# A change to a kernel

A Trainium2 kernel in Tile. Each change is traced through the code before it is run; then its result is given, and at the end why.

## The inputs

From the reference program:

~~~python
D_MODEL = 2048
BATCH = 1
SEQ = 256
DEPTH = 1
CHUNK = 64
Q_BLOCK = 128
NORM_EPS = 1e-6
ROPE_THETA = 10000.0
MASK_VALUE = -1e30
HG_HEADS = 4
HG_DK = 128
HG_DV = 128
HG_WIDTH = HG_HEADS * HG_DV
SB_HEADS = 6
SB_DH = 128
SB_WIDTH = SB_HEADS * SB_DH
MLA_HEADS = 6
MLA_NOPE = 128
MLA_ROPE = 64
MLA_V = 128
MLA_Q_RANK = 512
MLA_KV_RANK = 256
MLA_WIDTH = MLA_HEADS * MLA_V
MIX_WIDTH = HG_WIDTH + SB_WIDTH + MLA_WIDTH
IN_SIZES = (HG_HEADS * HG_DK, HG_HEADS * HG_DK, HG_WIDTH, HG_WIDTH,
            SB_WIDTH, SB_WIDTH, SB_WIDTH, MLA_Q_RANK, MLA_KV_RANK + MLA_ROPE)
IN_COLS = 4 * HG_WIDTH + 3 * SB_WIDTH + MLA_Q_RANK + MLA_KV_RANK + MLA_ROPE
D_FF = ((8 * D_MODEL + 3 * 256 - 1) // (3 * 256)) * 256
kernel_name = 'hybrid_hgrn2_stickbreak_mla_block'
_first_inputs = setup_inputs
_narrow_inputs = setup_inputs
~~~

The reference program's inputs, by name, type and shape:

~~~text
x: float32 [1, 256, 2048]
positions: int32 [1, 256]
attn_norm_g: float32 [1, 2048]
w_in: float32 [1, 2048, 5184]
hg_lower_bounds: float32 [1, 512]
hg_norm_g: float32 [1, 512]
sb_norm_g: float32 [1, 768]
mla_q_norm_g: float32 [1, 512]
mla_w_uq: float32 [1, 512, 1152]
mla_kv_norm_g: float32 [1, 256]
mla_w_ukv: float32 [1, 256, 1536]
mla_out_norm_g: float32 [1, 768]
w_o: float32 [1, 2048, 2048]
ffn_norm_g: float32 [1, 2048]
w_gate: float32 [1, 2048, 5632]
w_up: float32 [1, 2048, 5632]
w_down: float32 [1, 5632, 2048]
final_norm_g: float32 [2048]
~~~

## The kernel

This version passes the check below.

~~~python
import math
from contextlib import ExitStack
import numpy as np
import concourse.bass as bass
import concourse.tile as tile
from concourse import mybir
F32 = mybir.dt.float32
F32R = mybir.dt.float32r
BF16 = mybir.dt.bfloat16
I32 = mybir.dt.int32
AF = mybir.ActivationFunctionType
ALU = mybir.AluOpType
AX = mybir.AxisListType
P = 128
D = 2048
S = 256
DFF = 5632
EPS = 1e-6
LEVELS = (64, 32, 16, 8, 4, 2, 1)
C_HQ, C_HF, C_HI, C_HG = 0, 512, 1024, 1536
C_SQ, C_SK, C_SV, C_CQ, C_CKV = 2048, 2816, 3584, 4352, 4864
G_ATTN, G_FFN, G_HG, G_SB, G_MLA, G_QN, G_KVN, G_END = 0, 16, 32, 36, 42, 48, 52, 54
K_ID, K_T, K_NU, K_NO, K_PM, K_ONE, K_FR, K_END = 0, 128, 256, 384, 512, 640, 641, 642
ROWS = {"w_in": 2048, "w_uq": 512, "w_ukv": 256, "w_o": 2048, "w_gate": 2048, "w_up": 2048, "w_down": 5632}
CUTS = {"w_in": 4 * (512,) + 6 * (384,) + (512, 320), "w_uq": 3 * (384,), "w_ukv": 4 * (384,), "w_o": 4 * (512,),
        "w_gate": 11 * (512,), "w_up": 11 * (512,), "w_down": 4 * (512,)}
def _turn_parts():
    from fractions import Fraction
    two_pi = Fraction("6.28318530717958647692528676655900576839433879875021164194988918461563281257")
    rest, parts = 1 / two_pi, []
    for _ in range(5):
        e = math.floor(math.log2(abs(float(rest))))
        unit = Fraction(2) ** (e - 11)
        part = round(rest / unit) * unit
        parts.append(float(part))
        rest -= part
    return parts
TURN = _turn_parts()
AHEAD = 400
WIDTH = 2
SABBUFS = 3
WARM = 9
MAGIC = 12582912.0
LOGEXP = "natural_log_exp_and_others"
def build(tc, x, xT, pos, gains, fgain, lbraw, w_in, w_uq, w_ukv, w_o, w_gate, w_up, w_down, cst, msk, out, dbg=None):
    nc = tc.nc
    pe, act, dve, pool, sp = nc.tensor, nc.scalar, nc.vector, nc.gpsimd, nc.sync
    dbg = dbg or {}
    es = ExitStack()
    cons = es.enter_context(tc.tile_pool(name="cons", bufs=1))
    slabp = es.enter_context(tc.tile_pool(name="slabp", bufs=4))
    actp = es.enter_context(tc.tile_pool(name="actp", bufs=16))
    resid = es.enter_context(tc.tile_pool(name="resid", bufs=1))
    small = es.enter_context(tc.tile_pool(name="small", bufs=1))
    psA = es.enter_context(tc.tile_pool(name="psA", bufs=4, space=bass.MemoryType.PSUM))
    psM = es.enter_context(tc.tile_pool(name="psM", bufs=4, space=bass.MemoryType.PSUM))
    uid = [0]
    def nm(s):
        uid[0] += 1
        return f"{s}_{uid[0]}"
    def acc_tile():
        return [psA.tile([P, 512], F32, name=nm("acc"), tag="acc") for _ in range(2)]
    def bank():
        return psM.tile([P, 512], F32, name=nm("bank"), tag="bank")
    def act_tile():
        return actp.tile([P, 2, 2, 256], F32R, name=nm("at"), tag="at")
    def sm(n, tag="sm", bufs=24):
        return small.tile([P, n], F32, name=nm(tag), tag=tag, bufs=bufs)
    def tt(o, a, b, op):
        dve.tensor_tensor(o, a, b, op=op)
    def stt(o, a, s, b, op0, op1):
        dve.scalar_tensor_tensor(o, a, s, b, op0=op0, op1=op1)
    def ts(o, a, s1, op0, s2=None, op1=None):
        if op1 is None:
            dve.tensor_scalar(o, a, s1, None, op0=op0)
        else:
            dve.tensor_scalar(o, a, s1, s2, op0=op0, op1=op1)
    ahead = [0]
    def split_w(w, r0, c0, n, pieces=1, between=None):
        raw = slabp.tile([P, 2, 512], F32, name=nm("raw"), tag="raw", bufs=4)
        with tc.high_priority(offset=ahead[0]):
            hi = slabp.tile([P, 2, 512], F32R, name=nm("hi"), tag="hi")
            lo = slabp.tile([P, 2, 512], F32R, name=nm("lo"), tag="lo")
            at = ROWS[w.tensor.name] * c0 + r0 * n
            wv = w[at:at + 2 * P * n].rearrange("(p t c) -> p t c", p=P, t=2)
            for j in range(pieces):
                js = slice(j * 2 // pieces, (j + 1) * 2 // pieces)
                if between and j:
                    between(j)
                sp.dma_start(raw[:, js, :n], wv[:, js, :])
            for j in range(pieces):
                js = slice(j * 2 // pieces, (j + 1) * 2 // pieces)
                act.copy(hi[:, js, :n], raw[:, js, :n])
                tt(lo[:, js, :n], raw[:, js, :n], hi[:, js, :n].bitcast(F32), ALU.subtract)
        return hi, lo
    def gemm_slab(acc, w, r0, c0, n, at, start, stop, pieces=1, between=None):
        gemm_mm(acc, split_w(w, r0, c0, n, pieces, between), n, at, start, stop)
        tick()
    tasks = []
    spawn = tasks.append
    def tick():
        for t in tasks[:WIDTH]:
            if next(t, tasks) is tasks:
                tasks.remove(t)
    def pause(n):
        for _ in range(n):
            yield
    def flush():
        while tasks:
            tick()
    def gemm_mm(acc, hilo, n, at, start, stop, bs=(0, 1), cs=None):
        hi, lo = hilo
        cs = cs or slice(0, n)
        for b in bs:
            for j in range(2):
                o = acc[b][:, cs]
                ah = at[:, 0, j, b * P:(b + 1) * P]
                al = at[:, 1, j, b * P:(b + 1) * P]
                pe.matmul(o, lhsT=ah, rhs=hi[:, j, cs], start=start and j == 0, stop=False)
                pe.matmul(o, lhsT=ah, rhs=lo[:, j, cs], start=False, stop=False)
                pe.matmul(o, lhsT=al, rhs=hi[:, j, cs], start=False, stop=stop and j == 1)
    def split_act(dst, j, src, g):
        act.activation(dst[:, 0, j, :], src, AF.Copy, scale=g)
        stt(dst[:, 1, j, :], src, g, dst[:, 0, j, :].bitcast(F32), ALU.mult, ALU.subtract)
    def ptt(o, a, b, op):
        pool.tensor_tensor(o, a, b, op=op)
    def pts(o, a, s1, op0, s2=None, op1=None):
        if op1 is None:
            pool.tensor_scalar(o, a, s1, None, op0=op0)
        else:
            pool.tensor_scalar(o, a, s1, s2, op0=op0, op1=op1)
    expo = cons.tile([P, 8], F32, name="expo")
    pool.memset(expo, -0.5)
    def rsqrt_mean(ss, n, cols):
        v = sm(cols)
        ts(v, ss, 1.0 / n, ALU.mult, EPS, ALU.add)
        r = sm(cols)
        pool.tensor_tensor(r, v, expo[:, :cols], op=ALU.pow)
        return r
    gcol = cons.tile([P, G_END], F32, name="gcol")
    sp.dma_start(gcol, gains)
    def gc(base, i):
        return gcol[:, base + i:base + i + 1]
    mix = tc.tile_pool(name="mix", bufs=1)
    mp = mix.__enter__()
    def big(tag, shape=(P, 2, 512), dt=F32, bufs=1):
        return mp.tile(list(shape), dt, name=nm(tag), tag=tag, bufs=bufs)
    zeros = big("sab", (P, 512), BF16, bufs=SABBUFS)
    pool.memset(zeros, 0.0)
    idle = bank()
    for _ in range(WARM):
        pe.matmul(idle, lhsT=zeros[:, 0:P], rhs=zeros, start=True, stop=True)
    K = cons.tile([P, K_END], F32, name="cst")
    M = big("msk", (P, len(LEVELS), P), I32)
    xts = []
    r1ps = bank()
    sqs = big("scx", (P, 2, 256))
    def load_x(i):
        raw = big(("L1", "L2", "L3", "L4", "L5", "L6", "L7", "L0")[i], (P, 2, 256))
        at = act_tile()
        xv = xT[i * 65536:(i + 1) * 65536].rearrange("(p t n) -> p t n", p=P, t=2)
        pieces = 2 if i == 0 else 1
        def piece(p):
            js = slice(p * 2 // pieces, (p + 1) * 2 // pieces)
            sp.dma_start(raw[:, js, :], xv[:, js, :])
            for j in range(js.start, js.stop):
                split_act(at, j, raw[:, j, :], gc(G_ATTN, 2 * i + j))
        piece(0)
        xts.append((at, raw))
        return piece
    def sumsq_x(i):
        raw = xts[i][1]
        if i == 0:
            act.activation(sqs, raw, AF.Square)
            return
        sq = big("on", (P, 2, 256), bufs=2)
        act.activation(sq, raw, AF.Square)
        pool.tensor_tensor(sqs, sqs, sq, op=ALU.add)
        if i == 7:
            for b in range(2):
                for j in range(2):
                    pe.matmul(r1ps[:, b:b + 1], lhsT=sqs[:, j, b * P:(b + 1) * P], rhs=K[:, K_ONE:K_ONE + 1],
                              start=(j == 0), stop=(j == 1))
    def proj_in(c0, n, hook=None):
        acc = acc_tile()
        for i in range(8):
            rest = hook(i) if hook else None
            gemm_slab(acc, w_in, i * 256, c0, n, xts[i][0], i == 0, i == 7, 2 if hook else 1, rest)
        return acc
    def transpose4(src, dst=None):
        ps = bank()
        for j, row in enumerate(src):
            for b, s in enumerate(row):
                pe.transpose(ps[:, j * 256 + b * P: j * 256 + (b + 1) * P], s, K[:, K_ID:K_ID + P])
        return ps
    act.preload_act_table_set(LOGEXP)
    lb = big("qk2", (P, 512), bufs=2)
    oml = big("qk2", (P, 512), bufs=2)
    def lower_bounds():
        lt = big("sq", (P, 512), bufs=2)
        sp.dma_start(lb, lbraw.partition_broadcast(P))
        tt(lb, lb, lb, ALU.subtract)
        act.activation(lt, lb, AF.Exp)
        act.activation(lt, lt, AF.Ln)
        tt(lb, lb, lt, ALU.subtract)
        act.activation(lb, lb, AF.Exp)
        tt(lb, lb, lb, ALU.subtract)
        ts(oml, lb, -1.0, ALU.mult, 1.0, ALU.add)
    def first_hook(i):
        piece = load_x(i)
        if i == 6:
            sp.dma_start(K, cst)
        if i >= 1:
            sumsq_x(i - 1)
        if i == 7:
            lower_bounds()
        return piece if i == 0 else None
    acc = proj_in(C_HF, 512, first_hook)
    ahead[0] = AHEAD
    sumsq_x(7)
    ss1 = sm(2)
    act.copy(ss1, r1ps[:, 0:2])
    r1 = rsqrt_mean(ss1, D, 2)
    nr1 = sm(2, "nr1", 1)
    ts(nr1, r1, -1.0, ALU.mult)
    rq1 = sm(2, "rq1", 1)
    ts(rq1, r1, 128.0 ** -0.5, ALU.mult)
    sp.dma_start(M, msk)
    def rt(i):
        return resid.tile([P, 2, 512], F32, name=nm("R"), tag=f"R{i}")
    posi = big("sA", (P, 256), bufs=6).bitcast(I32)
    sp.dma_start(posi, pos.partition_broadcast(P))
    ang = big("sA", (P, 256), bufs=6)
    tc.keep_in_program_order(pool.tensor_copy(ang, posi))
    pts(ang, ang, K[:, K_FR:K_FR + 1], ALU.mult)
    angh = big("spl", (P, 256), F32R, bufs=SABBUFS)
    act.copy(angh, ang)
    angh = angh.bitcast(F32)
    angl = big("spl", (P, 256), bufs=SABBUFS)
    ptt(angl, ang, angh, ALU.subtract)
    fr = big("cs", (P, 2, 256))
    turn = fr[:, 1, :]
    pool.memset(turn, 0.0)
    tmp0 = big("sA", (P, 256), bufs=6)
    tmp1 = big("sA", (P, 256), bufs=6)
    for src, cnt in ((angh, 5), (angl, 4)):
        for k in range(cnt):
            pts(tmp0, src, TURN[k], ALU.mult, MAGIC, ALU.add)
            pts(tmp0, tmp0, -MAGIC, ALU.add)
            pts(tmp1, src, TURN[k], ALU.mult)
            ptt(tmp1, tmp1, tmp0, ALU.subtract)
            ptt(turn, turn, tmp1, ALU.add)
            pts(tmp0, turn, MAGIC, ALU.add, -MAGIC, ALU.add)
            ptt(turn, turn, tmp0, ALU.subtract)
    pts(fr[:, 0, :], turn, 0.25, ALU.add)
    pts(tmp0, fr[:, 0, :], MAGIC, ALU.add, -MAGIC, ALU.add)
    ptt(fr[:, 0, :], fr[:, 0, :], tmp0, ALU.subtract)
    pts(fr, fr, 0.49999994, ALU.min, -0.49999994, ALU.max)
    f = rt(0)
    kn = big("L0")
    for b in range(2):
        act.activation(f[:, b, :], acc[b], AF.Sigmoid, scale=r1[:, b:b + 1])
        act.activation(kn[:, b, :], acc[b], AF.Sigmoid, scale=nr1[:, b:b + 1])
    tc.keep_in_program_order(act.preload_act_table_set(LOGEXP))
    omlb = oml.unsqueeze(1).broadcast_to([P, 2, 512])
    lbb = lb.unsqueeze(1).broadcast_to([P, 2, 512])
    tt(f, f, omlb, ALU.mult)
    tt(f, f, lbb, ALU.add)
    la = rt(1)
    lc = rt(2)
    ts(la, f, 2.0 ** -60, ALU.max)
    act.activation(la, la, AF.Ln)
    ts(lc, f, 2.0 ** 60, ALU.mult, 1.0, ALU.min)
    ts(lc, lc, 2.0 ** -64, ALU.max)
    act.activation(lc, lc, AF.Ln)
    tt(la, la, lc, ALU.add)
    tt(kn, kn, omlb, ALU.mult)
    gT = big("L1", (P, 4, 256))
    kT = big("L2", (P, 4, 256))
    def natural_T(dst, src, hp):
        ps = transpose4([[src[:, b, (2 * hp + j) * P:(2 * hp + j + 1) * P] for b in range(2)] for j in range(2)])
        act.copy(dst[:, 2 * hp:2 * hp + 2, :], ps.rearrange("p (h n) -> p h n", h=2))
    def hg_decay():
        yield from pause(6)
        for hp in range(2):
            ps = bank()
            for j in range(2):
                h = 2 * hp + j
                for b in range(2):
                    pe.matmul(ps[:, j * 256 + b * P: j * 256 + (b + 1) * P], lhsT=la[:, b, h * P:(h + 1) * P],
                              rhs=K[:, K_T:K_T + P], start=True, stop=True)
            act.copy(gT[:, 2 * hp:2 * hp + 2, :], ps.rearrange("p (h n) -> p h n", h=2))
            natural_T(kT, kn, hp)
    spawn(hg_decay())
    acc = proj_in(C_HQ, 512)
    qn = big("L3")
    qT = big("L4", (P, 4, 256))
    for b in range(2):
        act.activation(qn[:, b, :], acc[b], AF.Copy, scale=r1[:, b:b + 1])
    def halves(t, m):
        v = t.rearrange("p h (n two m) -> p (h n) two m", two=2, m=m)
        return v[:, :, 0, :], v[:, :, 1, :]
    sc = big("L5", (P, 8, P))
    S = big("qk2", (P, 4, P), bufs=2)
    scx = big("scx", (P, 4, 128))
    def level_parts(li):
        m = LEVELS[li]
        n = 1024 // (2 * m)
        E = rt(li % 2).rearrange("p a (h n) -> p (a h) n", n=256)
        X = (rt(3) if li == 0 else rt(2) if li % 2 else big("L6")).rearrange("p a (h n) -> p (a h) n", n=256)
        g0, g1 = halves(gT, m)
        e0, e1 = halves(E, m)
        ref = g0[:, :, m - 1:m].broadcast_to([P, n, m])
        tt(e0, ref, g0, ALU.subtract)
        if m == 64:
            act.activation(e0, e0, AF.Exp)
            act.activation(e1, g1, AF.Exp)
        else:
            tt(e1, g1, ref, ALU.subtract)
            act.activation(E, E, AF.Exp)
        k0, _ = halves(kT, m)
        _, q1 = halves(qT, m)
        x0, x1 = halves(X, m)
        tt(x0, e0, k0, ALU.mult)
        tt(x1[:, n // 2:], e1[:, :n // 2], q1[:, :n // 2], ALU.mult)
        tt(x1[:, :n // 2], e1[:, n // 2:], q1[:, n // 2:], ALU.mult)
        return X
    def level_scores(li, X):
        ps = bank()
        W = X.rearrange("p h (b n) -> p (h b) n", b=2)
        for u in range(4):
            pe.matmul(ps[:, u * P:(u + 1) * P], lhsT=W[:, u, :], rhs=W[:, 4 + u, :], start=True, stop=True)
        pv = ps.rearrange("p (u n) -> p u n", u=4)
        if li == 0:
            dve.tensor_copy(S, pv)
        else:
            dve.copy_predicated(S, M[:, li:li + 1, :].broadcast_to([P, 4, P]), pv)
    def settle_scores():
        ps = bank()
        for u in range(4):
            pe.transpose(ps[:, u * P:(u + 1) * P], S[:, u, :], K[:, K_ID:K_ID + P])
        upper = M[:, 0:1, :].broadcast_to([P, 4, P])
        dve.copy_predicated(sc[:, 0:4, :], upper, S)
        dve.copy_predicated(sc[:, 4:8, :], upper, ps.rearrange("p (u n) -> p u n", u=4))
    def cross_parts(X64):
        eg = sm(8, "eg", 1).rearrange("p (h c) -> p h c", c=2)
        act.activation(eg, gT[:, :, 127:192:64], AF.Exp)
        ec = big("ec", (P, 4, 128))
        tt(ec[:, :, 0:64], gT[:, :, 127:128].broadcast_to([P, 4, 64]), gT[:, :, 64:128], ALU.subtract)
        act.activation(ec[:, :, 0:64], ec[:, :, 0:64], AF.Exp)
        act.activation(ec[:, :, 64:128], gT[:, :, 128:192], AF.Exp)
        kc = big("kc", (P, 4, 128))
        qc = big("qc", (P, 4, 128))
        tt(kc[:, :, 0:64], X64[:, :, 0:64], eg[:, :, 0:1].broadcast_to([P, 4, 64]), ALU.mult)
        tt(kc[:, :, 64:128], ec[:, :, 0:64], kT[:, :, 64:128], ALU.mult)
        tt(qc[:, :, 0:64], ec[:, :, 64:128], qT[:, :, 128:192], ALU.mult)
        for o, i in ((0, 2), (2, 0)):
            tt(qc[:, o:o + 2, 64:128], X64[:, i:i + 2, 192:256], eg[:, o:o + 2, 1:2].broadcast_to([P, 2, 64]), ALU.mult)
        return kc, qc
    def hg_scores():
        yield
        for hp in range(2):
            natural_T(qT, qn, hp)
        qk = rt(3)
        tt(qk, qn, kn, ALU.mult)
        dg = sm(8, "dg", 1)
        for b in range(2):
            dve.tensor_reduce(dg.rearrange("p (h b) -> p b h", b=2)[:, b, :], qk[:, b, :].rearrange("p (h k) -> p h k", h=4),
                              axis=AX.X, op=ALU.add)
        tt(sc, K[:, K_ID:K_ID + P].unsqueeze(1).broadcast_to([P, 8, P]),
           dg.unsqueeze(2).broadcast_to([P, 8, P]), ALU.mult)
        X = level_parts(0)
        yield
        kc, qc = cross_parts(X)
        yield
        for li in range(len(LEVELS)):
            nxt = level_parts(li + 1) if li + 1 < len(LEVELS) else None
            if li == 1:
                ps = bank()
                for h in range(4):
                    pe.matmul(ps[:, h * P:(h + 1) * P], lhsT=kc[:, h, :], rhs=qc[:, h, :], start=True, stop=True)
                act.copy(scx, ps.rearrange("p (h n) -> p h n", h=4))
            level_scores(li, X)
            X = nxt
            yield
            if li % 2:
                yield
        settle_scores()
    spawn(hg_scores())
    acc = proj_in(C_HI, 512)
    hv = big("L7")
    for b in range(2):
        act.activation(hv[:, b, :], acc[b], AF.Copy, scale=r1[:, b:b + 1])
    def finish(po, g0, rS=None, gate=None):
        po = po.rearrange("p (b h v) -> p (b h) v", b=2, h=2)
        sq = big("sq", (P, 512), bufs=2).rearrange("p (r v) -> p r v", r=4)
        act.activation(sq, po, AF.Square)
        ss = sm(4)
        dve.tensor_reduce(ss, sq, axis=AX.X, op=ALU.add)
        if rS is not None:
            tt(ss, ss, rS, ALU.mult)
            tt(ss, ss, rS, ALU.mult)
        r = rsqrt_mean(ss, P, 4)
        if rS is not None:
            r2 = sm(4)
            tt(r2, r, rS, ALU.mult)
            r = r2
        on = big("on", (P, 512), bufs=2).rearrange("p (r v) -> p r v", r=4)
        tt(on, po, r.unsqueeze(2).broadcast_to([P, 4, P]), ALU.mult)
        if gate is not None:
            tt(on.rearrange("p (b h) v -> p b h v", b=2), on.rearrange("p (b h) v -> p b h v", b=2),
               gate.rearrange("p b (h v) -> p b h v", h=2), ALU.mult)
        return on
    mixT = {}
    def deliver(on, k, g0):
        ps = transpose4([[on[:, 2 * b + h, :] for b in range(2)] for h in range(2)])
        at = act_tile()
        for h in range(2):
            split_act(at, h, ps[:, h * 256:(h + 1) * 256], gc(g0, h))
        mixT[k] = at
    acc = proj_in(C_HG, 512)
    flush()
    hg = big("L3")
    for b in range(2):
        act.activation(hg[:, b, :], acc[b], AF.Silu, scale=r1[:, b:b + 1])
    def hg_out(hp):
        po = bank()
        for b in range(2):
            for j in range(2):
                h = 2 * hp + j
                o = po[:, b * 256 + j * P: b * 256 + (j + 1) * P]
                pe.matmul(o, lhsT=sc[:, 2 * h + b, :], rhs=hv[:, b, h * P:(h + 1) * P], start=True, stop=(b == 0))
                if b == 1:
                    pe.matmul(o, lhsT=scx[:, h, :], rhs=hv[:, 0, h * P:(h + 1) * P], start=False, stop=True)
        on = finish(po, G_HG + 2 * hp, gate=hg[:, :, hp * 256:(hp + 1) * 256])
        yield from pause(2 + hp)
        deliver(on, hp, G_HG + 2 * hp)
    spawn(hg_out(0))
    spawn(hg_out(1))
    acc = proj_in(C_CQ, 512)
    cq = big("L0")
    ssq = sm(2)
    for b in range(2):
        act.activation(cq[:, b, :], acc[b], AF.Copy, scale=r1[:, b:b + 1])
        junk = big("sq", (P, 512), bufs=2)
        act.activation(junk, cq[:, b, :], AF.Square, accum_out=ssq[:, b:b + 1])
    rq = rsqrt_mean(ssq, 512, 2)
    for b in range(2):
        ts(cq[:, b, :], cq[:, b, :], rq[:, b:b + 1], ALU.mult)
    cqT = []
    def cq_T():
        yield
        yield
        for i in range(2):
            ps = transpose4([[cq[:, b, (2 * i + j) * P:(2 * i + j + 1) * P] for b in range(2)] for j in range(2)])
            at = act_tile()
            for j in range(2):
                split_act(at, j, ps[:, j * 256:(j + 1) * 256], gc(G_QN, 2 * i + j))
            cqT.append(at)
    spawn(cq_T())
    acc = proj_in(C_CKV, 320)
    flush()
    ckv = rt(3)[:, :, 0:384]
    sskv = sm(2)
    for b in range(2):
        act.activation(ckv[:, b, 0:320], acc[b][:, 0:320], AF.Copy, scale=r1[:, b:b + 1])
        dve.tensor_copy(ckv[:, b, 320:384], ckv[:, b, 256:320])
        junk = big("sq", (P, 512), bufs=2)
        act.activation(junk[:, 0:256], ckv[:, b, 0:256], AF.Square, accum_out=sskv[:, b:b + 1])
    rkv = rsqrt_mean(sskv, 256, 2)
    for b in range(2):
        ts(ckv[:, b, 0:256], ckv[:, b, 0:256], rkv[:, b:b + 1], ALU.mult)
    rope = big("L6", (P, 4, 256))
    tc.keep_in_program_order(act.activation(fr, fr, AF.Sin, scale=6.2831845))
    tc.keep_in_program_order(act.preload_act_table_set(LOGEXP))
    cosb = fr[:, 0:1, :]
    sinb = fr[:, 1:2, :]
    def up_T(w, c0, ats, dst, n):
        hl = [split_w(w, i * 256, c0, n * P) for i in range(len(ats))]
        a = [t.rearrange("p (c n) -> p c n", n=256) for t in acc_tile()]
        last = 2 * len(ats) - 1
        for h in range(n):
            o = a[h // 2][:, h % 2, :]
            ws = slice(h * P, (h + 1) * P)
            for i, at in enumerate(ats):
                hi, lo = hl[i]
                for j in range(2):
                    pe.matmul(o, lhsT=hi[:, j, ws], rhs=at[:, 0, j, :], start=(2 * i + j == 0), stop=False)
                    pe.matmul(o, lhsT=hi[:, j, ws], rhs=at[:, 1, j, :], start=False, stop=False)
                    pe.matmul(o, lhsT=lo[:, j, ws], rhs=at[:, 0, j, :], start=False, stop=(2 * i + j == last))
        act.copy(dst[:, 0:2, :], a[0].rearrange("p c n -> p (c n)"))
        act.copy(dst[:, 2:3, :], a[1][:, 0:1, :])
    nu = big("nu", (P, P), F32R)
    act.copy(nu, K[:, K_NU:K_NU + P])
    sqk = {}
    sbA = {}
    def sb_proj(nme, g):
        c0, r = {"q": (C_SQ, rq1), "k": (C_SK, r1), "v": (C_SV, r1)}[nme]
        a = proj_in(c0 + g * 384, 384)
        t = big(("L0", "L4")[g], (P, 2, 384)) if nme == "v" else rt(2 * g + (nme == "k"))[:, :, 0:384]
        for b in range(2):
            act.activation(t[:, b, :], a[b][:, :384], AF.Copy, scale=r[:, b:b + 1])
        sqk[nme, g] = t
    def select_diag(t):
        v = t.rearrange("p (c n) -> p c n", n=P)[:, 0:3:2, :]
        pool.affine_select(v, v, pattern=[[0, 2], [1, P]], compare_op=ALU.is_gt, fill=0.0, base=0, channel_multiplier=-1)
    def sb_scores(h):
        g, hh = divmod(h, 3)
        cs = slice(hh * P, (hh + 1) * P)
        ps = transpose4([[sqk[nme, g][:, b, cs] for b in range(2)] for nme in "qk"])
        qk2 = big("qk2", (P, 2, 256), bufs=2)
        act.copy(qk2, ps.rearrange("p (a n) -> p a n", a=2))
        yield
        z = bank()
        pe.matmul(z[:, 0:256], lhsT=qk2[:, 1, 0:P], rhs=qk2[:, 0, :], start=True, stop=False, skip_group_check=True)
        pe.matmul(z[:, 256:384], lhsT=qk2[:, 1, P:256], rhs=qk2[:, 0, P:256], start=False, stop=False, skip_group_check=True)
        ab = big("sab", (P, 384), bufs=SABBUFS)
        act.activation(ab, z[:, 0:384], AF.Abs)
        act.activation(ab, ab, AF.Exp, scale=-1.0)
        act.activation(ab, ab, AF.Ln, bias=1.0)
        spl = big("spl", (P, 384), bufs=SABBUFS)
        stt(spl, z[:, 0:384], 0.0, ab, ALU.max, ALU.add)
        select_diag(spl)
        sph = big("sq", (P, 384), F32R, bufs=2)
        act.copy(sph, spl)
        sl = big("on", (P, 384), F32R, bufs=2)
        tt(sl, spl, sph.bitcast(F32), ALU.subtract)
        yield from pause(3)
        pe.matmul(z[:, 0:384], lhsT=nu, rhs=sph, start=False, stop=False, skip_group_check=True)
        pe.matmul(z[:, 0:384], lhsT=nu, rhs=sl, start=False, stop=False, skip_group_check=True)
        pe.matmul(z[:, 128:256], lhsT=K[:, K_NO:K_NO + P], rhs=spl[:, 256:384], start=False, stop=True, skip_group_check=True)
        A = big("sA", (P, 384), bufs=6)
        act.activation(A, z[:, 0:384], AF.Exp)
        select_diag(A)
        sbA[h] = A
    def sb_out(pair):
        po = bank()
        for b in range(2):
            for j in range(2):
                h = 2 * pair + j
                g, hh = divmod(h, 3)
                v = sqk["v", g]
                A = sbA[h]
                cs = slice(hh * P, (hh + 1) * P)
                o = po[:, b * 256 + j * P: b * 256 + (j + 1) * P]
                pe.matmul(o, lhsT=A[:, b * P:(b + 1) * P], rhs=v[:, 0, cs], start=True, stop=(b == 0))
                if b == 1:
                    pe.matmul(o, lhsT=A[:, 256:384], rhs=v[:, 1, cs], start=False, stop=True)
        on = finish(po, G_SB + 2 * pair)
        yield
        yield
        deliver(on, 2 + pair, G_SB + 2 * pair)
    qnT = [big("L2", (P, 3, 256)), big("L1", (P, 3, 256))]
    knT = [big("L4", (P, 3, 256)), big("L5", (P, 3, 256))]
    mv = [big("L7", (P, 2, 384)), big("L3", (P, 2, 384))]
    ckvT = act_tile()
    def mla_proj():
        yield
        ps = transpose4([[ckv[:, b, j * P:(j + 1) * P] for b in range(2)] for j in range(2)])
        for j in range(2):
            split_act(ckvT, j, ps[:, j * 256:(j + 1) * 256], gc(G_KVN, j))
        ps = transpose4([[ckv[:, b, 256:384] for b in range(2)]])
        act.copy(rope[:, 3, :], ps[:, 0:256])
        up_T(w_uq, 768, cqT, rope[:, 0:3, :], 3)
        yield
        yield
        sw = []
        for i in range(2):
            ps = bank()
            for j in range(2):
                pe.matmul(ps[:, j * 256:(j + 1) * 256], lhsT=K[:, K_PM:K_PM + P], rhs=rope[:, 2 * i + j, :], start=True, stop=True)
            sw.append(ps)
        for i in range(2):
            t = big("sq", (P, 2, 256), bufs=2)
            tt(t, sw[i].rearrange("p (a n) -> p a n", a=2), sinb.broadcast_to([P, 2, 256]), ALU.mult)
            rv = rope[:, 2 * i:2 * i + 2, :]
            tt(rv, rv, cosb.broadcast_to([P, 2, 256]), ALU.mult)
            tt(rv, rv, t, ALU.add)
        for g in range(2):
            yield
            up_T(w_uq, g * 384, cqT, qnT[g], 3)
        for g in range(2):
            yield
            up_T(w_ukv, g * 384, [ckvT], knT[g], 3)
            a = acc_tile()
            gemm_mm(a, split_w(w_ukv, 0, 768 + g * 384, 384), 384, ckvT, True, True)
            for b in range(2):
                act.copy(mv[g][:, b, :], a[b][:, 0:384])
    scale = 192.0 ** -0.5
    def mla_pair(pair):
        S4 = sm(4)
        heads = [(2 * pair + j, *divmod(2 * pair + j, 3)) for j in range(2)]
        pr = []
        for j, (h, g, hh) in enumerate(heads):
            bp = slice(64 * (h % 2), 64 * (h % 2) + 64)
            s = bank()
            for c0, tb, ns in ((0, 0, 128), (128, 1, 256)):
                tsl = slice(tb * P, (tb + 1) * P)
                o = s[:, c0:c0 + ns]
                pe.matmul(o, lhsT=qnT[g][:, hh, tsl], rhs=knT[g][:, hh, 0:ns], start=True, stop=False)
                pe.matmul(o, lhsT=rope[bp, h // 2, tsl], rhs=rope[bp, 3, 0:ns], start=False, stop=True)
            dve.memset(s[0:64, 64:128], -1e30)
            dve.memset(s[0:64, 320:384], -1e30)
            mx = sm(2)
            dve.tensor_reduce(mx[:, 0:1], s[:, 0:128], axis=AX.X, op=ALU.max)
            dve.tensor_reduce(mx[:, 1:2], s[:, 128:384], axis=AX.X, op=ALU.max)
            ts(mx, mx, -scale, ALU.mult)
            p = big("sab", (P, 384), bufs=SABBUFS)
            act.activation(p[:, 0:128], s[:, 0:128], AF.Exp, bias=mx[:, 0:1], scale=scale, accum_out=S4[:, j:j + 1])
            act.activation(p[:, 128:384], s[:, 128:384], AF.Exp, bias=mx[:, 1:2], scale=scale, accum_out=S4[:, 2 + j:3 + j])
            pr.append(p)
        yield
        yield
        pTs = []
        for p in pr:
            ps = bank()
            for i in range(3):
                pe.transpose(ps[:, i * P:(i + 1) * P], p[:, i * P:(i + 1) * P], K[:, K_ID:K_ID + P])
            pT = big("spl", (P, 384), bufs=SABBUFS)
            act.copy(pT, ps[:, 0:384])
            pTs.append(pT)
        yield
        po = bank()
        for j, (h, g, hh) in enumerate(heads):
            pT = pTs[j]
            cs = slice(hh * P, (hh + 1) * P)
            pe.matmul(po[:, j * P:(j + 1) * P], lhsT=pT[:, 0:P], rhs=mv[g][:, 0, cs], start=True, stop=True)
            o = po[:, 256 + j * P:256 + (j + 1) * P]
            pe.matmul(o, lhsT=pT[:, P:256], rhs=mv[g][:, 0, cs], start=True, stop=False)
            pe.matmul(o, lhsT=pT[:, 256:384], rhs=mv[g][:, 1, cs], start=False, stop=True)
        rS = sm(4)
        dve.reciprocal(rS, S4)
        on = finish(po, G_MLA + 2 * pair, rS=rS)
        yield
        yield
        deliver(on, 5 + pair, G_MLA + 2 * pair)
    spawn(mla_proj())
    sb_proj("q", 0)
    sb_proj("k", 0)
    flush()
    for i in range(3):
        spawn(sb_scores(i))
        spawn(mla_pair(i))
    sb_proj("q", 1)
    sb_proj("k", 1)
    for h in range(3, 6):
        spawn(sb_scores(h))
    sb_proj("v", 0)
    flush()
    spawn(sb_out(0))
    sb_proj("v", 1)
    flush()
    spawn(sb_out(1))
    spawn(sb_out(2))
    x2 = []
    for g in range(4):
        t = rt(g)
        sp.dma_start(t, x[:, g * 512:(g + 1) * 512].rearrange("(b p) c -> p b c", p=P))
        x2.append(t)
    x2T = {}
    ss2 = sm(8, "ss2", 1)
    early = (0, 1, 5, 6, 7)
    finalk = (2, 3, 4)
    def wo_part(a, g, ks, first, last):
        for i, k in enumerate(ks):
            gemm_slab(a, w_o, k * 256, g * 512, 512, mixT[k], first and i == 0, last and i == len(ks) - 1)
    accs = [acc_tile(), acc_tile()]
    for g in range(2):
        wo_part(accs[g], g, early, True, False)
    flush()
    if "mixT" in dbg:
        for i in range(8):
            sp.dma_start(dbg["mixT"][i], mixT[i].bitcast(F32))
    mix.__exit__(None, None, None)
    late = es.enter_context(tc.tile_pool(name="late", bufs=2))
    def wo_end(a, g):
        t = x2[g]
        for b in range(2):
            tt(t[:, b, :], t[:, b, :], a[b], ALU.add)
            junk = late.tile([P, 512], F32, name=nm("junk"), tag="junk", bufs=1)
            act.activation(junk, t[:, b, :], AF.Square, accum_out=ss2[:, 2 * g + b:2 * g + b + 1])
        def turn_x2():
            yield
            for i in range(2):
                ps = transpose4([[t[:, b, (2 * i + j) * P:(2 * i + j + 1) * P] for b in range(2)] for j in range(2)])
                at = act_tile()
                for j in range(2):
                    split_act(at, j, ps[:, j * 256:(j + 1) * 256], gc(G_FFN, 4 * g + 2 * i + j))
                x2T[2 * g + i] = at
        spawn(turn_x2())
    for g in range(2):
        wo_part(accs[g], g, finalk, False, True)
        wo_end(accs[g], g)
    for g in range(2, 4):
        a = acc_tile()
        wo_part(a, g, early, True, False)
        wo_part(a, g, finalk, False, True)
        wo_end(a, g)
    if "x2" in dbg:
        for g in range(4):
            sp.dma_start(dbg["x2"][:, g * 512:(g + 1) * 512].rearrange("(b p) c -> p b c", p=P), x2[g])
    ssum = sm(2)
    dve.tensor_reduce(ssum, ss2.rearrange("p (g b) -> p b g", b=2), axis=AX.X, op=ALU.add)
    r2 = rsqrt_mean(ssum, D, 2)
    hid = {}
    def ff(w, c0):
        a = acc_tile()
        for i in range(8):
            gemm_slab(a, w, i * 256, c0, 512, x2T[i], i == 0, i == 7)
        return a
    def turn_hid(g, hh):
        yield
        for i in range(2):
            ps = transpose4([[hh[:, b, (2 * i + j) * P:(2 * i + j + 1) * P] for b in range(2)] for j in range(2)])
            n = 2 * g + i
            at = act_tile() if n < 8 else late.tile([P, 2, 2, 256], F32R, name=nm("ht"), tag="ht", bufs=14)
            pv = ps.rearrange("p (j n) -> p j n", j=2)
            act.copy(at[:, 0, :, :], pv)
            tt(at[:, 1, :, :], pv, at[:, 0, :, :].bitcast(F32), ALU.subtract)
            hid[n] = at
    for g in range(11):
        a = ff(w_gate, g * 512)
        sg = late.tile([P, 2, 512], F32, name=nm("sg"), tag="sg", bufs=1)
        for b in range(2):
            act.activation(sg[:, b, :], a[b], AF.Silu, scale=r2[:, b:b + 1])
        a = ff(w_up, g * 512)
        hh = late.tile([P, 2, 512], F32, name=nm("hh"), tag="hh", bufs=1)
        for b in range(2):
            stt(hh[:, b, :], a[b], r2[:, b:b + 1], sg[:, b, :], ALU.mult, ALU.mult)
        spawn(turn_hid(g, hh))
    gf = late.tile([P, D], F32, name="gf", bufs=1)
    sp.dma_start(gf, fgain.partition_broadcast(P))
    ss3 = sm(10, "ss3", 1)
    def settle(g, b, a, cs, col):
        tb = x2[g][:, b, cs]
        tt(tb, tb, a[b][:, cs], ALU.add)
        junk = late.tile([P, 512], F32, name=nm("junk"), tag="junk", bufs=1)
        act.activation(junk[:, cs], tb, AF.Square, accum_out=ss3[:, 5 * b + col:5 * b + col + 1])
    def finish_rows(b, cols):
        ssum = sm(1)
        dve.tensor_reduce(ssum, ss3[:, 5 * b:5 * b + cols], axis=AX.X, op=ALU.add)
        r3 = rsqrt_mean(ssum, D, 1)
        for k in range(4):
            o = x2[k][:, b, :]
            if k in (0, 2):
                act.activation(o, o, AF.Copy, scale=r3)
            elif k == 3:
                stt(o, o, r3, gf[:, k * 512:], ALU.mult, ALU.mult)
            else:
                ts(o, o, r3, ALU.mult)
            sp.dma_start(out[b * P:(b + 1) * P, k * 512:(k + 1) * 512], o)
    whole, left, right = slice(0, 512), slice(0, 256), slice(256, 512)
    for g in range(4):
        a = acc_tile()
        held = 4 if g == 3 else 0
        for k in range(22 - held):
            gemm_slab(a, w_down, k * 256, g * 512, 512, hid[k], k == 0, k == 21)
        if not held:
            for b in range(2):
                settle(g, b, a, whole, g)
                tb = x2[g][:, b, :]
                tt(tb, tb, gf[:, g * 512:(g + 1) * 512], ALU.mult)
            continue
        hl = [(k, split_w(w_down, k * 256, g * 512, 512)) for k in range(22 - held, 22)]
        for k, w in hl:
            gemm_mm(a, w, 512, hid[k], False, k == 21, (0,))
        settle(g, 0, a, whole, 3)
        finish_rows(0, 4)
        for k, w in hl:
            gemm_mm(a, w, 512, hid[k], False, k == 21, (1,), left)
        settle(g, 1, a, left, 3)
        tr = x2[g][:, 1, right]
        tt(tr, tr, a[1][:, right], ALU.add)
        a = acc_tile()
        for k, w in hl:
            gemm_mm(a, w, 512, hid[k], k == hl[0][0], k == 21, (1,), right)
        settle(g, 1, a, right, 4)
        finish_rows(1, 5)
    es.close()
def _constants():
    i = np.arange(P)
    cst = np.zeros((P, K_END), np.float32)
    cst[:, K_ID:K_ID + P] = np.eye(P)
    cst[:, K_T:K_T + P] = (i[:, None] <= i[None, :]) & (i[:, None] // 64 == i[None, :] // 64)
    cst[:, K_NU:K_NU + P] = -(i[:, None] >= i[None, :]).astype(np.float32)
    cst[:, K_NO:K_NO + P] = -1.0
    for p in range(P):
        if p % 64 < 32:
            cst[p + 32, K_PM + p] = -1.0
        else:
            cst[p - 32, K_PM + p] = 1.0
    cst[:, K_ONE] = 1.0
    cst[:, K_FR] = (10000.0 ** (-np.arange(0, 64, 2) / 64)).astype(np.float32)[i % 32]
    msk = np.zeros((P, len(LEVELS), P), np.int32)
    for li, m in enumerate(LEVELS):
        msk[:, li, :] = (i[:, None] // (2 * m) == i[None, :] // (2 * m)) & (i[:, None] // m != i[None, :] // m)
    msk[:, 0, :] = i[:, None] < i[None, :]
    return cst, msk.reshape(P, -1)
def _slabs(name, w):
    parts, c0 = [], 0
    for n in CUTS[name]:
        parts.append(w[:, c0:c0 + n].reshape(-1, 2, P, n).transpose(0, 2, 1, 3).ravel())
        c0 += n
    return np.concatenate(parts)
def arrays_of(inputs):
    g = lambda n: np.asarray(inputs[n])
    asc = np.ascontiguousarray
    col = lambda n: g(n).reshape(-1, P).T
    gains = np.concatenate([col(n) for n in ("attn_norm_g", "ffn_norm_g", "hg_norm_g", "sb_norm_g", "mla_out_norm_g",
                                             "mla_q_norm_g", "mla_kv_norm_g")], axis=1)
    uq = g("mla_w_uq")[0].reshape(512, 6, 192)
    uq = np.concatenate([uq[:, :, :128].reshape(512, 768), uq[:, :, 128:].reshape(512, 384)], axis=1)
    ukv = g("mla_w_ukv")[0].reshape(256, 6, 2, 128).transpose(0, 2, 1, 3).reshape(256, 1536)
    cst, msk = _constants()
    x = g("x")[0]
    weights = {"w_in": g("w_in")[0], "w_uq": uq, "w_ukv": ukv, "w_o": g("w_o")[0], "w_gate": g("w_gate")[0],
               "w_up": g("w_up")[0], "w_down": g("w_down")[0]}
    return {
        "x": asc(x), "xT": x.T.reshape(8, 2, P, S).transpose(0, 2, 1, 3).ravel(), "pos": asc(g("positions")[0]), "gains": asc(gains), "fgain": asc(g("final_norm_g")),
        "lbraw": asc(g("hg_lower_bounds")[0]), **{n: _slabs(n, w) for n, w in weights.items()}, "cst": cst, "msk": msk,
    }
def kernel(**inputs):
    import concourse.bacc as bacc
    from concourse.bass_utils import run_bass_kernel_spmd
    arrays = arrays_of(inputs)
    nc = bacc.Bacc("TRN2", target_bir_lowering=False, num_devices=1)
    aps = {n: nc.dram_tensor(n, a.shape, mybir.dt.from_np(a.dtype), kind="ExternalInput").ap() for n, a in arrays.items()}
    out = nc.dram_tensor("out_0_dram", (S, D), F32, kind="ExternalOutput").ap()
    with tile.TileContext(nc) as tc:
        build(tc, **aps, out=out)
    r = run_bass_kernel_spmd(nc, [arrays], core_ids=[0])
    return r.results[0]["out_0_dram"].reshape(1, S, D)
~~~

## The check

Each version is built for the chip and then run in the instruction-level simulator with its race detector on. The run must end, and the outputs must be finite and agree with the reference within bounds. A version can fail by a data race, a semaphore race, a deadlock, NaN or inf, wrong values, a read of memory that it has not written, or a refusal by the build. The simulator fills memory that was never written with NaN and refuses most reads of bytes that still belong to an earlier tile. Tile gives a tile its slot at its first write; tiles of one tag take their slots in the order in which the code first writes them, while other ready work may be reordered; a deadlock over slots is found when the kernel is built.

## Change 1, to the kernel above

~~~diff
--- before.py
+++ after.py
@@ -40,6 +40,8 @@
 WIDTH = 2
 SABBUFS = 3
 WARM = 9
+RAWS = 4
+FAST = 4
 MAGIC = 12582912.0
 LOGEXP = "natural_log_exp_and_others"
 def build(tc, x, xT, pos, gains, fgain, lbraw, w_in, w_uq, w_ukv, w_o, w_gate, w_up, w_down, cst, msk, out, dbg=None):
@@ -49,7 +51,7 @@
     es = ExitStack()
     cons = es.enter_context(tc.tile_pool(name="cons", bufs=1))
     slabp = es.enter_context(tc.tile_pool(name="slabp", bufs=4))
-    actp = es.enter_context(tc.tile_pool(name="actp", bufs=16))
+    actp = es.enter_context(tc.tile_pool(name="actp", bufs=18))
     resid = es.enter_context(tc.tile_pool(name="resid", bufs=1))
     small = es.enter_context(tc.tile_pool(name="small", bufs=1))
     psA = es.enter_context(tc.tile_pool(name="psA", bufs=4, space=bass.MemoryType.PSUM))
@@ -77,7 +79,7 @@
             dve.tensor_scalar(o, a, s1, s2, op0=op0, op1=op1)
     ahead = [0]
     def split_w(w, r0, c0, n, pieces=1, between=None):
-        raw = slabp.tile([P, 2, 512], F32, name=nm("raw"), tag="raw", bufs=4)
+        raw = slabp.tile([P, 2, 512], F32, name=nm("raw"), tag="raw", bufs=RAWS)
         with tc.high_priority(offset=ahead[0]):
             hi = slabp.tile([P, 2, 512], F32R, name=nm("hi"), tag="hi")
             lo = slabp.tile([P, 2, 512], F32R, name=nm("lo"), tag="lo")
@@ -672,21 +674,42 @@
         for i in range(8):
             sp.dma_start(dbg["mixT"][i], mixT[i].bitcast(F32))
     mix.__exit__(None, None, None)
-    late = es.enter_context(tc.tile_pool(name="late", bufs=2))
+    dram = es.enter_context(tc.tile_pool(name="dram", bufs=1, space=bass.MemoryType.DRAM))
+    x2kept = []
+    ffp = es.enter_context(tc.tile_pool(name="ffp", bufs=2))
     def wo_end(a, g):
         t = x2[g]
         for b in range(2):
             tt(t[:, b, :], t[:, b, :], a[b], ALU.add)
-            junk = late.tile([P, 512], F32, name=nm("junk"), tag="junk", bufs=1)
+            junk = ffp.tile([P, 512], F32, name=nm("s1"), tag="s1", bufs=1)
             act.activation(junk, t[:, b, :], AF.Square, accum_out=ss2[:, 2 * g + b:2 * g + b + 1])
+        kept = dram.tile([P, 2, 512], F32, name=nm("kept"), tag=f"kept{g}", bufs=1)
+        act.dma_start(kept, t)
+        x2kept.append(kept)
         def turn_x2():
             yield
             for i in range(2):
+                n = 2 * g + i
                 ps = transpose4([[t[:, b, (2 * i + j) * P:(2 * i + j + 1) * P] for b in range(2)] for j in range(2)])
-                at = act_tile()
+                if n >= FAST:
+                    at = act_tile()
+                    for j in range(2):
+                        split_act(at, j, ps[:, j * 256:(j + 1) * 256], gc(G_FFN, 2 * n + j))
+                    x2T[n] = at
+                    continue
+                A = ffp.tile([P, 8, P], F32, name=nm("T"), tag="T")
                 for j in range(2):
-                    split_act(at, j, ps[:, j * 256:(j + 1) * 256], gc(G_FFN, 4 * g + 2 * i + j))
-                x2T[2 * g + i] = at
+                    act.activation(A[:, 2 * j:2 * j + 2, :], ps[:, j * 256:(j + 1) * 256].rearrange("p (b n) -> p b n", b=2),
+                                   AF.Copy, scale=gc(G_FFN, 2 * n + j))
+                tt(A[:, 4, :], A[:, 1, :], A[:, 3, :], ALU.add)
+                tt(A[:, 5, :], A[:, 4, :], A[:, 0, :], ALU.subtract)
+                tt(A[:, 6, :], A[:, 1, :], A[:, 0, :], ALU.subtract)
+                tt(A[:, 7, :], A[:, 2, :], A[:, 5, :], ALU.subtract)
+                ah = actp.tile([P, 8, P], F32R, name=nm("at"), tag="at")
+                al = actp.tile([P, 8, P], F32R, name=nm("at"), tag="at")
+                act.copy(ah, A)
+                tt(al, A, ah.bitcast(F32), ALU.subtract)
+                x2T[n] = (ah, al)
         spawn(turn_x2())
     for g in range(2):
         wo_part(accs[g], g, finalk, False, True)
@@ -702,39 +725,117 @@
     ssum = sm(2)
     dve.tensor_reduce(ssum, ss2.rearrange("p (g b) -> p b g", b=2), axis=AX.X, op=ALU.add)
     r2 = rsqrt_mean(ssum, D, 2)
+    def acc1():
+        return psA.tile([P, 512], F32, name=nm("acc"), tag="acc")
+    def load(w, r0, c0, spare=False):
+        if spare:
+            raw = ffp.tile([P, 2, 512], F32, name=nm("rawb"), tag="rawb", bufs=RAWS)
+        else:
+            raw = slabp.tile([P, 2, 512], F32, name=nm("raw"), tag="raw", bufs=RAWS)
+        at = ROWS[w.tensor.name] * c0 + r0 * 512
+        sp.dma_start(raw, w[at:at + 2 * P * 512].rearrange("(p t c) -> p t c", p=P, t=2))
+        return raw
+    def halve(src, js, hi=None, lo=None):
+        hi = hi or slabp.tile([P, 2, 512], F32R, name=nm("hi"), tag="hi")
+        lo = lo or slabp.tile([P, 2, 512], F32R, name=nm("lo"), tag="lo")
+        act.copy(hi[:, js, :], src[:, js, :])
+        tt(lo[:, js, :], src[:, js, :], hi[:, js, :].bitcast(F32), ALU.subtract)
+        return hi, lo
+    def fast_weights(wa, wb, r0, c0):
+        with tc.high_priority(offset=ahead[0]):
+            ra, rb = load(wa, r0, c0), load(wb, r0, c0, True)
+            T = ffp.tile([P, 4, 512], F32, name=nm("T"), tag="T")
+            ptt(T[:, 0, :], rb[:, 0, :], ra[:, 0, :], ALU.subtract)
+            ptt(T[:, 1, :], rb[:, 0, :], rb[:, 1, :], ALU.subtract)
+            tt(T[:, 2, :], rb[:, 1, :], T[:, 0, :], ALU.subtract)
+            ptt(T[:, 3, :], ra[:, 1, :], T[:, 2, :], ALU.subtract)
+            a = halve(ra, slice(0, 2))
+            b = halve(rb, slice(1, 2))
+            hT = ffp.tile([P, 4, 512], F32R, name=nm("hT"), tag="hT")
+            lT = ffp.tile([P, 4, 512], F32R, name=nm("lT"), tag="lT")
+            for js in (slice(0, 2), slice(2, 4)):
+                halve(T, js, hT, lT)
+        return a, b, (hT, lT)
+    PRODUCTS = (("p1", 0, 0, 0), ("p6", 5, 2, 2), ("p7", 6, 2, 1), ("p5", 4, 2, 0),
+                ("c11", 2, 0, 1), ("c21", 3, 2, 3), ("c12", 7, 1, 1))
+    def fast_unit(accs, ws, forms, start):
+        ah, al = forms
+        for name, f, which, k in PRODUCTS:
+            hi, lo = ws[which]
+            o = accs[name]
+            last = name[0] == "p" and start == "last"
+            pe.matmul(o, lhsT=ah[:, f, :], rhs=hi[:, k, :], start=start is True, stop=False)
+            pe.matmul(o, lhsT=ah[:, f, :], rhs=lo[:, k, :], start=False, stop=False)
+            pe.matmul(o, lhsT=al[:, f, :], rhs=hi[:, k, :], start=False, stop=last)
+    def plain_unit(accs, wa, wb, at, start, stop):
+        for nme, b, (hi, lo) in (("c11", 0, wa), ("c21", 1, wa), ("c12", 0, wb), ("c22", 1, wb)):
+            o = accs[nme]
+            for j in range(2):
+                ah = at[:, 0, j, b * P:(b + 1) * P]
+                al = at[:, 1, j, b * P:(b + 1) * P]
+                pe.matmul(o, lhsT=ah, rhs=hi[:, j, :], start=start and nme == "c22" and j == 0, stop=False)
+                pe.matmul(o, lhsT=ah, rhs=lo[:, j, :], start=False, stop=False)
+                pe.matmul(o, lhsT=al, rhs=hi[:, j, :], start=False, stop=stop and j == 1)
+    def part(tag, bufs=1):
+        return ffp.tile([P, 512], F32, name=nm(tag), tag=tag, bufs=bufs)
+    def turn_hid(g, hs):
+        if g < 6:
+            f = actp.tile([P, 2, 512], F32, name=nm("at"), tag="at")
+        elif g < 10:
+            f = rt(g - 6)
+        else:
+            f = ffp.tile([P, 2, 512], F32, name=nm("hf"), tag="hf", bufs=1)
+        for i in range(2):
+            ps = transpose4([[hs[b][:, (2 * i + j) * P:(2 * i + j + 1) * P] for b in range(2)] for j in range(2)])
+            act.copy(f[:, i, :], ps)
+            hidf[2 * g + i] = f[:, i, :]
+            yield
+    hidf = {}
+    for g in range(11):
+        accs = {}
+        for i in range(FAST):
+            ws = fast_weights(w_gate, w_up, i * 256, g * 512)
+            if not accs:
+                for n in ("p1", "p6", "p7", "p5"):
+                    accs[n] = bank()
+                for n in ("c11", "c21", "c12", "c22"):
+                    accs[n] = acc1()
+            fast_unit(accs, ws, x2T[i], True if i == 0 else "last" if i == FAST - 1 else False)
+        u1, u3, u2, u4 = part("s1"), part("u3"), part("u2", 2), part("v", 2)
+        act.copy(u1, accs["p1"])
+        tt(u2, u1, accs["p6"], ALU.add)
+        tt(u3, u2, accs["p7"], ALU.add)
+        tt(u2, u2, accs["p5"], ALU.add)
+        tt(u4, u3, accs["p5"], ALU.add)
+        for i in range(FAST, 8):
+            with tc.high_priority(offset=ahead[0]):
+                wa = halve(load(w_gate, i * 256, g * 512), slice(0, 2))
+                wb = halve(load(w_up, i * 256, g * 512, True), slice(0, 2))
+            plain_unit(accs, wa, wb, x2T[i], i == FAST, i == 7)
+            if g == 0 and i == FAST:
+                flush()
+            tick()
+        for b, (ug, cg, uu, cu) in enumerate(((u1, "c11", u2, "c12"), (u3, "c21", u4, "c22"))):
+            tt(ug, ug, accs[cg], ALU.add)
+            act.activation(ug, ug, AF.Silu, scale=r2[:, b:b + 1])
+            tt(uu, uu, accs[cu], ALU.add)
+            stt(uu, uu, r2[:, b:b + 1], ug, ALU.mult, ALU.mult)
+        spawn(turn_hid(g, (u2, u4)))
     hid = {}
-    def ff(w, c0):
-        a = acc_tile()
-        for i in range(8):
-            gemm_slab(a, w, i * 256, c0, 512, x2T[i], i == 0, i == 7)
-        return a
-    def turn_hid(g, hh):
-        yield
-        for i in range(2):
-            ps = transpose4([[hh[:, b, (2 * i + j) * P:(2 * i + j + 1) * P] for b in range(2)] for j in range(2)])
-            n = 2 * g + i
-            at = act_tile() if n < 8 else late.tile([P, 2, 2, 256], F32R, name=nm("ht"), tag="ht", bufs=14)
-            pv = ps.rearrange("p (j n) -> p j n", j=2)
-            act.copy(at[:, 0, :, :], pv)
-            tt(at[:, 1, :, :], pv, at[:, 0, :, :].bitcast(F32), ALU.subtract)
-            hid[n] = at
-    for g in range(11):
-        a = ff(w_gate, g * 512)
-        sg = late.tile([P, 2, 512], F32, name=nm("sg"), tag="sg", bufs=1)
-        for b in range(2):
-            act.activation(sg[:, b, :], a[b], AF.Silu, scale=r2[:, b:b + 1])
-        a = ff(w_up, g * 512)
-        hh = late.tile([P, 2, 512], F32, name=nm("hh"), tag="hh", bufs=1)
-        for b in range(2):
-            stt(hh[:, b, :], a[b], r2[:, b:b + 1], sg[:, b, :], ALU.mult, ALU.mult)
-        spawn(turn_hid(g, hh))
-    gf = late.tile([P, D], F32, name="gf", bufs=1)
-    sp.dma_start(gf, fgain.partition_broadcast(P))
+    def split_hid(n):
+        if n < 18:
+            at = act_tile()
+        else:
+            at = ffp.tile([P, 2, 2, 256], F32R, name=nm("T"), tag="T")
+        f = hidf[n].rearrange("p (j n) -> p j n", j=2)
+        act.copy(at[:, 0, :, :], f)
+        tt(at[:, 1, :, :], f, at[:, 0, :, :].bitcast(F32), ALU.subtract)
+        hid[n] = at
     ss3 = sm(10, "ss3", 1)
     def settle(g, b, a, cs, col):
         tb = x2[g][:, b, cs]
         tt(tb, tb, a[b][:, cs], ALU.add)
-        junk = late.tile([P, 512], F32, name=nm("junk"), tag="junk", bufs=1)
+        junk = ffp.tile([P, 512], F32, name=nm("s1"), tag="s1", bufs=1)
         act.activation(junk[:, cs], tb, AF.Square, accum_out=ss3[:, 5 * b + col:5 * b + col + 1])
     def finish_rows(b, cols):
         ssum = sm(1)
@@ -745,21 +846,34 @@
             if k in (0, 2):
                 act.activation(o, o, AF.Copy, scale=r3)
             elif k == 3:
-                stt(o, o, r3, gf[:, k * 512:], ALU.mult, ALU.mult)
+                stt(o, o, r3, gf[k], ALU.mult, ALU.mult)
             else:
                 ts(o, o, r3, ALU.mult)
             sp.dma_start(out[b * P:(b + 1) * P, k * 512:(k + 1) * 512], o)
+    gf = []
     whole, left, right = slice(0, 512), slice(0, 256), slice(256, 512)
     for g in range(4):
         a = acc_tile()
         held = 4 if g == 3 else 0
         for k in range(22 - held):
+            if g == 0:
+                with tc.high_priority(offset=ahead[0]):
+                    split_hid(k)
+                if k in (14, 16, 18, 20):
+                    i = (k - 14) // 2
+                    x2[i] = rt(i)
+                    sp.dma_start(x2[i], x2kept[i])
             gemm_slab(a, w_down, k * 256, g * 512, 512, hid[k], k == 0, k == 21)
+        if g == 0:
+            for i in range(2):
+                t = ffp.tile([P, 2, 512], F32, name=nm("hT"), tag="hT")
+                sp.dma_start(t, fgain[i * 1024:(i + 1) * 1024].partition_broadcast(P))
+                gf += [t[:, 0, :], t[:, 1, :]]
         if not held:
             for b in range(2):
                 settle(g, b, a, whole, g)
                 tb = x2[g][:, b, :]
-                tt(tb, tb, gf[:, g * 512:(g + 1) * 512], ALU.mult)
+                tt(tb, tb, gf[g], ALU.mult)
             continue
         hl = [(k, split_w(w_down, k * 256, g * 512, 512)) for k in range(22 - held, 22)]
         for k, w in hl:
@@ -823,7 +937,7 @@
     import concourse.bacc as bacc
     from concourse.bass_utils import run_bass_kernel_spmd
     arrays = arrays_of(inputs)
-    nc = bacc.Bacc("TRN2", target_bir_lowering=False, num_devices=1)
+    nc = bacc.Bacc("TRN2", target_bir_lowering=False, num_devices=1, dynamic_dma_scratch_size=1024)
     aps = {n: nc.dram_tensor(n, a.shape, mybir.dt.from_np(a.dtype), kind="ExternalInput").ap() for n, a in arrays.items()}
     out = nc.dram_tensor("out_0_dram", (S, D), F32, kind="ExternalOutput").ap()
     with tile.TileContext(nc) as tc:
~~~

### Trace

1. The diff in its order.
 - `RAWS = 4`, `FAST = 4`; `actp` goes from 16 to 18 slots of tag `at` (4096 B each); `raw` keeps four slots.
 - `late` gives way to `dram` (tags `kept0..3`) and `ffp`, whose default is `bufs=2`.
 - `wo_end` stores `t` to DRAM by `act.dma_start(kept, t)`; `turn_x2` makes eight forms for n < 4 (tag `T`, then two `at` tiles), one `at` tile otherwise.
 - Gate and up are computed by `fast_weights`/`fast_unit` for i in 0..3 and by `plain_unit` for 4..7; four `bank` and four `acc` tiles per g.
 - `turn_hid` keeps fp32 in `at`, `R0..R3` and `hf`; `split_hid` writes `at` or `T`.
 - `gf` becomes four slices of two `hT` tiles; `x2` is reloaded from `kept`; `settle` uses `s1`.
 - The Bacc call gets `dynamic_dma_scratch_size=1024`.

2. Does the seven-product scheme give the right sums? With `ps[:, j*256 + b*128]`, A indices 0..3 are A11, A21, A12, A22. Index 4 = A21+A22, 5 = that − A11, 6 = A21−A11, 7 = A12−index 5. With `ra` = (B11, B21) and `rb` = (B12, B22): T0 = B12−B11, T1 = B12−B22, T2 = B22−T0, T3 = B21−T2. `p7` multiplies two negated factors, so its sign is right; `c21` takes A22·T3, also right. Then u1 = P1, u2 = P1+P6, u3 = u2+P7, u2 += P5, u4 = u3+P5, and c11, c21, c12, c22 are added to the matching quadrants. This is the Winograd form. `halve(rb, slice(1, 2))` fills only k = 1, and only `("c12", 7, 1, 1)` reads it.

3. PSUM flags. At i = 0 `start is True` for all seven products, each in its own bank. At i = 3 `"last"` stops the p products. In `plain_unit` only `c22` starts, at i = 4, j = 0; c11, c21 and c12 continue. Each bank holds one group, so the zero region of the Trainium skill's PSUM page reaches no other group. The four `bank` tiles are read into u1..u4 before the ticks that transpose, so those transposes get slots.

4. Are `x2T[6]`, `x2T[7]` ready? The task of g = 3 is spawned after the last w_o slab and runs in `flush()` after the plain unit of i = 4 in g = 0. `x2T[6]` is first read at i = 6. `x2T[4]` and `x2T[5]` come from g = 2's task, ticked during g = 3. The order closes the question.

5. GpSimd operands: `ptt` in `fast_weights` reads `ra`, `rb`, `T`, all SBUF. The DVE additions take one PSUM tensor each (`tt(u2, u1, accs["p6"], ...)`), within the PSUM page's limit of one.

6. Does the late pool fit? `ffp` in bytes per partition: s1 2048; T, hT, lT 2 × 8192 each = 49152; rawb 16384; u3 2048; u2 4096; v 4096; hf 4096. Sum 81920. With `slabp` 49152, `actp` 73728 and `resid` 16384 the total is 221184. Even if `cons` and `small` are counted generously, rounded up to 128 B per tile, they add at most 3072 and about 3840: at most 228096. 224 KiB less the 1024 scratch is 228352. It fits, narrowly.

7. Slots of `at` during w_o and the feed-forward. Eight mixT tiles plus eight from g = 0, 1 plus two from g = 2 make 18; g = 3's two come after mixT is done. Then 12 x2T tiles plus six `f` tiles (`g < 6`) make 18. In the down projection n = 0..11 take the 12 slots that x2T gave up, and n = 12..17 take those of the six `f` tiles, each read out by `split_hid` at n ≤ 11. So 18 `hid` tiles fill all 18 slots.

8. R tags: `f = rt(g - 6)` for g = 6..9 holds hidf 12..19. `x2[i] = rt(i)` is at k = 14, 16, 18, 20, after `split_hid` of 12/13, 14/15, 16/17, 18/19. The reload follows the last read, and `kept` was written long before. These close.

9. What remains is n = 18..21: `at = ffp.tile([P, 2, 2, 256], F32R, name=nm("T"), tag="T")`. How many slots has `T`? No `bufs` is given, so the pool's two. The slots are shared whole, each sized to the largest tile (8192 B); a 4096 B tile still takes one. The T tiles of `fast_weights` are finished by then, so both slots are free at n = 18.
 n = 18 takes one, n = 19 the other. n = 20 needs the release of `hid[18]` or `hid[19]`.

10. When are those released? `hid[k]` is read by `gemm_slab(a, w_down, ..., hid[k], ...)` for g = 0, 1, 2 and by the held block of g = 3, `for k in range(22 - held, 22)` = 18..21, in three passes. So the last read of `hid[18]` is the `right` pass of g = 3.

11. Can that last read happen before `hid[20]` is written? Down-projection g = 0 needs `hid[20]` and `hid[21]` to finish its two `acc` banks. `settle(0, ...)` reads those banks only after the k = 21 matmuls. With four `acc` slots, g = 0 and g = 1 take all of them; g = 1 also needs `hid[20]`. g = 2's accumulators wait for g = 0's to be released, and g = 3's come after. So `hid[20]`'s write waits on a read in g = 3, which waits on g = 0's completion, which waits on `hid[20]`. No reordering breaks the cycle: the release depends on all accessors of `hid[18]`.

12. Could another tile relieve it? `hid[18]` is one object kept in the dictionary for all four g and is never rebuilt; `T` has no other `bufs`. A count of homes gives 18 + 2 = 20 for 22 tiles.

13. Weighing: algebra, PSUM groups, reload order and space all close. The two missing slots of `T` are certain on every schedule, and a slot cycle shows while the kernel is built. The forecast is a deadlock at the first write of `hid[20]`.

Verdict before the run: it deadlocks (chance of passing: 4 in 100).

### Result

The version deadlocked.

~~~text
DeadlockException: Deadlock detected!
Tile T_1695_8253 (needed by I-8254, InstTensorCopy from kernel.py::831) is waiting for a slot of tag 'T' of pool 'ffp' (bufs=2); all of that tag's slots are held by T_1686_8209, T_1691_8232.
Tile hi_1781_8718 (needed by I-8721, InstTensorCopy from kernel.py::95) is waiting for a slot of tag 'hi' of pool 'slabp' (bufs=4); all of that tag's slots are held by hi_1698_8259, hi_1702_8280, hi_1771_8672, hi_1774_8690.
Tile raw_1792_8789 (needed by I-8792, InstDMACopy from kernel.py::92) is waiting for a slot of tag 'raw' of pool 'slabp' (bufs=4); all of that tag's slots are held by raw_1780_8717, raw_1783_8735, raw_1786_8753, raw_1789_8771.
If the tiles on a line above must be live at the same time, raise bufs= for their tag or give some of them another tag.
  line 943, in kernel: with tile.TileContext(nc) as tc:
~~~

## Trying a fix

Step 9 found it. `T_1695_8253`, waiting at the copy in `split_hid`, is `hid[20]`; the two holders, `T_1686_8209` and `T_1691_8232`, are `hid[18]` and `hid[19]`. The `hi` and `raw` lines are down-projection slabs queued behind it. A repair owes two more homes without new space, and `lT` is idle by then.

~~~diff
--- before.py
+++ after.py
@@ -827,5 +827,6 @@
             at = act_tile()
         else:
-            at = ffp.tile([P, 2, 2, 256], F32R, name=nm("T"), tag="T")
+            home = "T" if n < 20 else "lT"
+            at = ffp.tile([P, 2, 2, 256], F32R, name=nm(home), tag=home)
         f = hidf[n].rearrange("p (j n) -> p j n", j=2)
         act.copy(at[:, 0, :, :], f)
~~~

Eighteen `at` slots, two of `T` and two of `lT` hold all 22 tiles. `lT` is last used by `fast_weights` at g = 10, whose matmuls do not depend on the down projection; `gf` takes `hT`, not `lT`. A 4096 B tile fits an 8192 B slot, so the pool stays at 81920 B. What remains is a fault the deadlock hid, in values or in the reload through DRAM; the traced algebra and order speak against one. Chance of passing: 88 in 100.

The patched version passed the check.

The run confirms that two further homes end the deadlock: no second fault appeared, and the space, values and reload through DRAM passed the check. The patched version was not run on a chip. The patch cures the fault for the check. It adds no order among live tiles beyond the wait for the last `lT` reads of g = 10, and gives up no part of the change. No other printed place has the slip.

## Why change 1 failed

The deciding rule is that a tag has `bufs` slots, each held until its tile's last accessor. The message and the code show it: two slots of `T` cannot hold four tiles that are all read until g = 3. Before the change, n < 8 went to `act_tile()` and the other 14 to tag `ht` with `bufs=14`, so each of the 22 tiles had a slot of its own.

On a chip. The build stops while the instructions are being ordered, so no program exists and nothing reaches a chip.

The trace in hindsight. The forecast was right. Steps 9 to 11 decided it, and they hold. Step 6 rests on a guess that `dynamic_dma_scratch_size=1024` leaves 228352 B per partition; its 228096 recounts correctly from its own terms. The patched version keeps the same pools, slot counts and slot sizes, so its pass settles that the space suffices. It also keeps the algebra of step 2, the flags of step 3 and the reloads of step 8, and passes the check with them.

To carry over. When a change puts long-lived tiles into a tag, whether the tag is new or shared with short-lived tiles, count the tiles live together against that tag's `bufs`, and find whether the last read that frees a slot itself needs the tile still waiting.
